# A change to a kernel

A Trainium2 kernel in raw Bass. Each change is traced through the code before it is run; then its result is given, and at the end why.

## The inputs

From the reference program:

~~~python
D_MODEL = 1024
BATCH = 1
SEQ = 1024
DEPTH = 1
MEM_LEN = 256
EPS = 1e-6
NEG = -1e30
MAX_POS_OFFSET = 4096
MLA_HEADS = 4
MLA_NOPE = 64
MLA_ROPE = 32
MLA_V = 64
MLA_Q_RANK = 192
MLA_KV_RANK = 128
MLA_OUT = MLA_HEADS * MLA_V
ROPE_THETA = 10000.0
LRU_WIDTH = 512
LRU_BLOCKS = 8
LRU_BLOCK = LRU_WIDTH // LRU_BLOCKS
CONV_W = 4
LRU_C = 8.0
DIFF_HEADS = 4
DIFF_DK = 32
DIFF_DV = 2 * DIFF_DK
DIFF_QK = DIFF_HEADS * 2 * DIFF_DK
DIFF_OUT = DIFF_HEADS * DIFF_DV
MIX_WIDTH = MLA_OUT + LRU_WIDTH + DIFF_OUT
IN_SPLITS = (
    MLA_Q_RANK,
    MLA_Q_RANK + MLA_KV_RANK,
    MLA_Q_RANK + MLA_KV_RANK + MLA_ROPE,
    MLA_Q_RANK + MLA_KV_RANK + MLA_ROPE + LRU_WIDTH,
    MLA_Q_RANK + MLA_KV_RANK + MLA_ROPE + 2 * LRU_WIDTH,
    MLA_Q_RANK + MLA_KV_RANK + MLA_ROPE + 2 * LRU_WIDTH + DIFF_QK,
    MLA_Q_RANK + MLA_KV_RANK + MLA_ROPE + 2 * LRU_WIDTH + 2 * DIFF_QK,
)
N_BUCKETS = 32
MAX_DIST = 128
CROSS_HEADS = 4
CROSS_DH = D_MODEL // CROSS_HEADS
~~~

The reference program's inputs, by name, type and shape:

~~~text
x: float32 [1, 1024, 1024]
mem: float32 [1, 256, 1024]
positions: int32 [1, 1024]
rel_bias: float32 [32, 4]
norm_mix: float32 [1, 1024]
w_in: float32 [1, 1024, 2144]
mla_q_norm: float32 [1, 192]
mla_w_uq: float32 [1, 192, 384]
mla_kv_norm: float32 [1, 128]
mla_w_ukv: float32 [1, 128, 512]
lru_conv_w: float32 [1, 4, 512]
lru_conv_b: float32 [1, 512]
lru_w_a: float32 [1, 8, 64, 64]
lru_b_a: float32 [1, 8, 64]
lru_w_x: float32 [1, 8, 64, 64]
lru_b_x: float32 [1, 8, 64]
lru_lambda: float32 [1, 512]
diff_lambda: float32 [1, 4, 32]
diff_norm: float32 [1, 64]
out_norm_mla: float32 [1, 256]
out_norm_lru: float32 [1, 512]
w_out: float32 [1, 1024, 1024]
norm_cross: float32 [1, 1024]
norm_mem: float32 [1, 1024]
w_cq: float32 [1, 1024, 1024]
w_ckv: float32 [1, 1024, 2048]
w_co: float32 [1, 1024, 1024]
norm_ffn: float32 [1, 1024]
peer_w_q: float32 [1, 1024, 1024]
peer_keys: float32 [1, 2, 128, 64]
peer_u: float32 [1, 16384, 1024]
peer_v: float32 [1, 16384, 1024]
norm_final: float32 [1024]
~~~

## The kernel

This version passes the check below. Parts that the changes do not touch are left out, as marked.

~~~python
import math
from contextlib import ExitStack
import concourse.bass as bass
import numpy as np
from concourse import mybir
F32 = mybir.dt.float32
I32 = mybir.dt.int32
U32 = mybir.dt.uint32
ALU = mybir.AluOpType
ACT = mybir.ActivationFunctionType
AX_X = mybir.AxisListType.X
P = 128
D = 1024
KT = D // P
SEQ = 1024
NB = SEQ // P
MEM = 256
# ... lines 18 to 20 left out
MLA_H, NOPE, ROPE, MLA_V = 4, 64, 32, 64
Q_RANK, KV_RANK = 192, 128
MLA_SCALE = 1.0 / math.sqrt(NOPE + ROPE)
ROPE_THETA = 10000.0
LRU_W, LRU_G, CONV_W = 512, 64, 4
# ... lines 26 to 30 left out
CROSS_SCALE = 1.0 / math.sqrt(D // CROSS_H)
BUCKETS, MAX_DIST = 32, 128
HEADS, NKEYS, TOPK = 8, 128, 16
# ... lines 34 to 40 stand in the diff
MEM_SLICES = 4 * KT
BLOCK_SLICES = 2 * (IN_TILES + 4 * KT)
IN_SLICES = 2 * IN_TILES
CURVE = 2 * SEQ
# ... lines 45 to 47 left out
COL, N_COLS = {}, 0
# ... lines 49 to 71 left out
def on_vector(j):
    return j % SHARE == SHARE - 1
# ... lines 74 to 180 left out
SCALAR_STOPS = [
# ... lines 182 to 211 left out
    {"latents": (1, 7), "mla_up": (10,), "gates": (14, 18, 20), "mla_0": (28, 30), "mla_1": (30, 30), "mla_2": (32, 32),
     "mla_3": (32, 34), "diff_0": (34, 38, 42), "diff_1": (42, 42, 42), "diff_2": (47, 47, 48), "diff_3": (48, 51, 53),
     "norm_cross": (59,), "cross_q": (59, 60, 67), "cross_scores": (71,), "cross_mix": (73, 73, 74), "norm_ffn": (82,),
     "peer_q": (82, 84, 88), "peer_scores": (90,), "choose_1": (125, 125)},
# ... lines 216 to 218 left out
def pieces(p):
    return [i for i, at in enumerate(MEM_AT) if at == p]
LOOPS = [(1, 2, 2), (2, 3, 3), (3, 4, 4), (4, 5, 5), (5, 6, 6), (6, 7, 7), (7, 8, 8)]
GATE_LAG = 1
DIAG_LAG = STEP + 2
SUM_LAG = STEP + 5
# ... lines 225 to 231 stand in the diff
OUT_STEPS = 9
SUM_AT, SQUARE_AT, SCALE_AT, STORE_AT, HAND_AT = SUM_LAG, SUM_LAG + 1, SUM_LAG + 1, SUM_LAG + 3, SUM_LAG + 5
END = EXPERTS + SUM_LAG
def program(nc, x, wstream, columns, w_uq, w_ukv, w_gates, keys_t, ffn_gain, final_gain, mem, positions, pos_cols,
            rel_bias, diff_lambda, peer_u, peer_v, out):
    with ExitStack() as ctx:
        def sb(name, shape, dt=F32):
            return ctx.enter_context(nc.sbuf_tensor(name, shape, dt))
        def pb(name, cols):
# ... lines 241 to 261 stand in the diff
        x_next = sb("x_next", [P, D])
        x_cur = sb("x_cur", [P, D])
        xs = sb("xs", [P, D])
        hT = sb("hT", [P, KT, P])
        e0 = sb("e0", [P, D])
        e1 = sb("e1", [P, D])
        pT = sb("pT", [P, KT, P])
        bias_t = sb("bias_t", [P, 2, SEQ])
# ... lines 270 to 274 left out
        small = sb("small", [P, 128])
# ... lines 276 to 283 left out
        ids_u = sb("ids_u", [P, EXPERTS], U32)
# ... lines 285 to 288 left out
        coef = acts
        diag = sb("diag", [P, 4, P])
        out_stat = sb("out_stat", [P, 8])
# ... lines 292 to 325 left out
        ps_sum = pb("ps_sum", D)
        ps_p = [pb("ps_p0", 512), pb("ps_p1", 512)]
        ps_s = pb("ps_s", D)
        h_cur = pb("h_cur", D)
# ... lines 330 to 337 left out
        consts_in, g_handed = sem("consts_in"), sem("g_handed")
# ... lines 339 to 353 left out
        handed = sem("handed")
        squared, rooted, scaled, turned, hT_made = (sem(n) for n in ("squared", "rooted", "scaled", "turned", "hT_made"))
        proj_out = [sem(f"proj_out{g}") for g in range(5)]
        lat_sq, lat_sum, lat_n = sem("lat_sq"), sem("lat_sum"), sem("lat_n")
        up_q, up_k, up_v, q_swap, q_nope, q_rope, k_rope, kv_out = (sem(n) for n in (
# ... lines 359 to 367 left out
        c_ps, c_max, c_exp, c_norm, c_turned, c_pT, co_ps, co_out = (sem(n) for n in (
            "c_ps", "c_max", "c_exp", "c_norm", "c_turned", "c_pT", "co_ps", "co_out"))
# ... lines 370 to 378 stand in the diff
        fin_sum, fin_sq, fin_made, fin_stored = sem("fin_sum"), sem("fin_sq"), sem("fin_made"), sem("fin_stored")
        class Steps:
# ... lines 381 to 392 left out
        def ge(eng, semaphore, value):
            if isinstance(value, int) and value <= 0:
                return
            eng.wait_ge(semaphore, value)
# ... lines 397 to 439 left out
        def stages(front, last=False):
            return {n: f for n, f in front.items() if n not in FIRST_STAGES and not (last and n in NEXT_STAGES)}
        def row_of(bp, p, lag):
            j = p - lag
# ... lines 444 to 449 stand in the diff
        def key_tiles(b):
            return 2 if isinstance(b, int) and b == 0 else wide[0]
        def turn_groups(b):
            n = key_tiles(b)
            half = (n + 1) // 2 if n <= 4 else 4
            return [(0, half, ps_p[1][:, :]), (half, n, ps_s[:, HALF:] if n <= 4 else ps_p[1][:, :])]
        def wait_more(eng, semaphore, waited, n):
            eng.wait_ge(semaphore, eng.snap(waited) + n)
            eng.reg_add(waited, waited, n)
        block = ctx.enter_context(nc.Block())
        @block.sync
        def _(sp):
# ... lines 462 to 476 left out
            sp.dma_start(table[:, :], rel_bias.partition_broadcast(P)).then_inc(rows_in, 16)
            sp.dma_start(g_cur[:, 0:4 * DK], diff_lambda.partition_broadcast(P)).then_inc(rows_in, 16)
# ... lines 479 to 482 left out
            sp.dma_start(rows[:, 11, :].bitcast(I32), positions.partition_broadcast(P)).then_inc(pos_in, 16)
            sp.dma_start(pos_i[:, :], pos_cols).then_inc(pos_in, 16)
            sp.dma_start(wuq[:, 0, :], w_uq[:, 0, :]).then_inc(consts_in, 16)
            sp.dma_start(wuq[0:Q_RANK - P, 1, :], w_uq[0:Q_RANK - P, 1, :]).then_inc(consts_in, 16)
# ... lines 487 to 493 stand in the diff
                for c in range(2):
                    sp.wait_ge(pre["rope_done"], c + 1)
                    for a in range(4):
                        sp.dma_start(rope_d[c, :, a * 256:(a + 1) * 256], (cosines, sines)[c][a * ROPE:(a + 1) * ROPE, :])\
# ... lines 498 to 504 left out
            def store_rows():
# ... lines 506 to 511 left out
                with sp.Else():
                    for reg, value in ((row_at, P), (col_at, 0), (row_step, P), (col_step, 0)):
                        sp.reg_mov(reg, value)
                    with sp.Fori(0, NB) as b:
                        for h in range(DIFF_H + 1):
                            sp.wait_ge(ones_made, 1)
                            sp.wait_ge(pre["band"], b * (DIFF_H + 1) + (h + 1))
                            sp.dma_start(bias_rows[h, bass.ds(b * P + P, P), 0:SEQ], rows[:, h, :]).then_inc(pre["stored"], 16)
                    sp.wait_ge(pre["stored"], 16 * (NB + 1) * (DIFF_H + 1))
# ... lines 521 to 525 left out
            def load_bias(b, h):
                turn = (h + 1) % (DIFF_H + 1)
                at, left = sp.snap(row_at, min_val=0, max_val=SEQ), sp.snap(col_at, min_val=0, max_val=SEQ)
# ... lines 529 to 539 left out
            def load_x(b):
                sp.wait_ge(ones_made, 1)
                ge(sp, bias_used, b * (DIFF_H + 1) - 1)
                sp.dma_start(x_in[:, :], x[bass.ds(b * P, P), :]).then_inc(x_landed, 16)
            def load_rope(b):
# ... lines 545 to 547 left out
                sp.dma_start(rope_t[NOPE:NOPE + ROPE, :, :],
                             rope_d[:, :, bass.ds(b * P, P)].rearrange("c r t -> r c t")).then_inc(rope_landed, 16)
# ... lines 550 to 554 left out
            front = {n: (lambda b, r=r: front_loads(b, per_tile * r[0], per_tile * r[1])) for n, r in w_at.items()}
# ... lines 556 to 589 left out
            front["project_3"], front["project_4"], front["mix_out"], front["cross_q"] = project_3, project_4, mix_out, cross_q
            for h in range(1, DIFF_H):
                front[f"diff_{h - 1}"] = lambda b, h=h: load_bias(b, h)
            mask_tiles = [2]
            def first_next(b):
                sp.wait_ge(first_packed, 16 * IN_TILES)
                front_loads(1, 0, per_tile * 3)
# ... lines 597 to 603 stand in the diff
            for first, last, wide[0] in LOOPS:
                mask_tiles[0] = max(n for f, _, n in LOOPS if f <= last)
                if first == NB - 1:
                    front["cross_q"] = lambda b: front_loads(b, per_tile * 25, per_tile * 33)
                with sp.Fori(first, last) as b:
                    pace.run(stages(front, last=first == NB - 1), b)
            sp.wait_ge(fin_stored, 16 * NB)
        @block.gpsimd
        def _(pool):
# ... lines 613 to 625 left out
            for t in (k_mla[:, :, P:], k_diff[:, :, P:], v_mla[:, 1:, :], v_diff[:, 1:, :]):
                pool.memset(t, 0.0).then_inc(cleared, 1)
# ... lines 628 to 663 stand in the diff
                wait()
                for j, start in enumerate(bucket_starts()):
# ... lines 666 to 676 left out
            with pool.Else():
# ... lines 678 to 693 left out
                pool.iota(ahead.bitcast(I32), [[1, SEQ]], base=0, channel_multiplier=-1).then_inc(ahead_made, 1)
# ... lines 695 to 715 left out
            pool.nop()
            pool.wait_ge(pre["rope_stored"], 128)
            pool.wait_ge(pre["stored"], 16 * (DIFF_H + 1))
# ... lines 719 to 727 stand in the diff
                if n % 2 == 0:
                    pe.wait_ge(w_landed[slot_of(n)], 16 * landings(n))
                return w_ring[:, slot_of(n), n % 2 * HALF:(n % 2 + 1) * HALF]
# ... lines 731 to 745 left out
            def mem_piece(i):
                if i == 0:
                    pe.wait_ge(pre["memT"], 2 * MT)
                if i < 2 * KT:
                    f, half = i // 2, i % 2
                    if f >= 4 and f % 2 == 0 and half == 0:
                        pe.wait_ge(pre["k_out"], f // 2 - 1)
                    w = mem_slice(i).rearrange("p (k c) -> p k c", k=4)
                    at = (f // 2) % 2 * HALF + (f % 2) * MEM
# ... lines 755 to 757 left out
                else:
                    n, kt = divmod(i - 2 * KT, KT)
                    if kt == 0:
                        pe.wait_ge(pre["v_out"], 2) if n else pe.wait_ge(pre["k_out"], 4)
# ... lines 762 to 773 left out
            def turn_scaled(b):
                pace.part(0.6)
                pe.wait_ge(scaled, b + 1)
                for g in range(2):
                    turn_half(feat_a, g)
# ... lines 779 to 790 left out
            def project(b, g, first, n):
                for i in range(n):
# ... lines 793 to 798 left out
                    if g < 4:
                        col_tile(b, first + i, dst)
                    else:
                        for half in range(2):
                            w = block_slice(b, 2 * (first + i) + half).rearrange("p (k c) -> p k c", k=4)
                            for k in range(4):
# ... lines 805 to 812 stand in the diff
                pe.matmul(ps_lat[:, P:2 * P], ones[:, :], sq[:, 2, :], start=True, stop=True).then_inc(lat_sum, 1)
            def mla_up(b):
                pe.wait_ge(lat_n, b + 1)
                pe.wait_ge(proj_out[3], b + 1)
                for h in range(MLA_H):
                    dst = ps_p[1][:, h * P:(h + 1) * P]
                    pe.matmul(dst, wuq[:, 0, h * P:(h + 1) * P], latent_n[:, 0, :], start=True, stop=False)
                    ins = pe.matmul(dst, wuq[0:64, 1, h * P:(h + 1) * P], latent_n[0:64, 1, :], start=False, stop=True)
                ins.then_inc(up_q, 1)
                pe.wait_ge(proj_out[4], b + 1)
                for h in range(MLA_H):
                    ins = pe.matmul(ps_p[0][0:NOPE, h * P:(h + 1) * P], wukv[:, 0, h * NOPE:(h + 1) * NOPE], latent_n[:, 2, :],
                                    start=True, stop=True)
                ins.then_inc(up_k, 1)
                pe.matmul(ps_up, latent_n[:, 2, :], wukv[:, 1, :], start=True, stop=True).then_inc(up_v, 1)
            def gates(b):
                pace.part(0.1)
                pe.wait_ge(conv_done, b + 1)
                pe.wait_ge(kv_out, 2 * b + 2)
# ... lines 832 to 869 left out
            def mla(b, h):
                if h == 0:
                    pe.wait_ge(q_nope, b + 1)
# ... lines 873 to 878 stand in the diff
                if h == 0:
                    pe.wait_ge(lru_done, b + 1)
# ... lines 881 to 902 left out
            def row_product(b, first, lhs, norm, made, count):
                for n in range(2):
                    for kt in range(KT):
# ... lines 906 to 912 left out
                        pe.matmul(ps_s[:, n * 512:(n + 1) * 512], lhs[:, kt, :], w, start=(kt == 0), stop=(kt == KT - 1)).then_inc(w_used, 1)
# ... lines 914 to 951 left out
            def peer_scores(b):
                pe.wait_ge(q_out, 4 * b + 4)
                for g in range(2):
                    pe.wait_ge(out_added, 4 * b + 4)
                    if g:
                        pe.wait_ge(k_out, 2 * b + 1)
                    for h in range(4):
                        ins = pe.matmul(ps_s[:, h * 2 * NKEYS:(h + 1) * 2 * NKEYS], feat_q[:, 4 * g + h, :], keys[:, :],
                                        start=True, stop=True)
                    ins.then_inc(k_ps, 1)
            front = {
                "norm_mix": turn_scaled, "latents": latents, "mla_up": mla_up, "gates": gates, "recur": recur,
# ... lines 964 to 966 left out
                "peer_scores": peer_scores,
            }
# ... lines 969 to 975 stand in the diff
            def add_row(bp, p):
                bp, j = row_of(bp, p, SUM_LAG)
# ... lines 978 to 988 stand in the diff
            pe.wait_ge(ones_made, 1)
            pe.wait_ge(consts_made, 3)
# ... lines 991 to 996 left out
            def first_up():
                pe.wait_ge(consts_in, 96)
                mla_up(0)
            def first_mla():
                pe.wait_ge(cleared, 6)
                mla(0, 0)
            pace = Pace(add_row, opening, TENSOR_STOPS)
# ... lines 1004 to 1012 stand in the diff
        def _(act):
            def copy(dst, src, scale=1.0):
                return act.activation(dst, src, ACT.Copy, scale=scale)
            def square_x(b, n):
# ... lines 1017 to 1020 left out
                act.activation((xs if n else e1)[:, :], (x_next if n else x_in)[:, :], ACT.Square, accum_out=small[:, n:n + 1]).then_inc(squared, 1)
            def square_mem():
                for t in range(MT):
# ... lines 1024 to 1026 left out
                    act.activation(pT[:, :, :].rearrange("p a b -> p (a b)"), mem_x[t][:, :], ACT.Square,
                                   accum_out=small[:, 122 + t:123 + t]).then_inc(pre["square"], 1)
            def out_curves():
                act.wait_ge(pre["curve_ps"], 1)
                for h in range(DIFF_H):
                    copy(curve[h][:, 0:near], bc(h_cur[:, h * P:h * P + 1], [P, near]))
                    copy(curve[h][:, near:SEQ], h_cur[:, h * P:(h + 1) * P]).then_inc(pre["curve"], 1)
            def early_exps():
                act.wait_ge(pre["abs"], 1)
                act.activation(small[:, 12:12 + LT], small[:, 8:8 + LT], ACT.Exp, scale=-1.0).then_inc(pre["exp"], 1)
                act.wait_ge(pre["lamsum"], 1)
                act.activation(lam_t[:, 2:4], lam_t[:, 0:2], ACT.Exp).then_inc(pre["lamexp"], 1)
            def spread_angles():
                act.wait_ge(cols_in, 16)
                at, own = slice(COL["freq"], COL["freq"] + 2), slice(NOPE, NOPE + ROPE)
                for a in (0, 1, 3):
                    copy(cols[a * ROPE:(a + 1) * ROPE, at], cols[own, at]).then_inc(pre["spread"], 1)
            def rope_sines():
                for c, t in enumerate((cosines, sines)):
# ... lines 1046 to 1048 left out
                    if c == 0:
                        act.nop().then_inc(pre["rope_done"], 1)
                    else:
                        act.activation(t, t, ACT.Copy, scale=col("sign")).then_inc(pre["rope_done"], 1)
            def opening(p):
                for i in pieces(p - 1):
                    i += 1
                    if i <= 2 * KT and i % 4 == 0:
                        f = i // 4 - 1
                        act.wait_ge(w_used, IN_SLICES + 4 * (f + 1))
                        copy(mem_k[:, 2 * f:2 * f + 2, :].rearrange("p a b -> p (a b)"), ps_sum[:, f % 2 * HALF:(f % 2 + 1) * HALF])\
                            .then_inc(pre["k_out"], 1)
                    elif i in (3 * KT, 4 * KT):
                        n = i // KT - 3
                        act.wait_ge(w_used, IN_SLICES + 2 * KT + KT * (n + 1))
                        for t in range(MT):
                            copy(mem_v[:, t, n * 512:(n + 1) * 512], ps_sum[:, t * 512:(t + 1) * 512]).then_inc(pre["v_out"], 1)
            def project_0(b):
# ... lines 1067 to 1069 left out
                copy(k_swap[NOPE:NOPE + ROPE, :], ps_p[0][96:128, P:2 * P]).then_inc(proj_out[0], 1)
            def project_1(b):
# ... lines 1072 to 1074 left out
                copy(k_diff[:, :, bass.ds(b * P, P)], ps_p[1][:, 2 * P:4 * P].rearrange("p (a t) -> p a t", a=2)).then_inc(proj_out[1], 1)
# ... lines 1076 to 1084 left out
            def project_4(b):
                pace.part(1)
                act.wait_ge(w_used, products(b, 34))
                copy(v_diff[:, bass.ds(b, 1), :].rearrange("p a c -> p (a c)"), ps_p[0][:, 0:2 * P]).then_inc(proj_out[4], 1)
            def mla_up(b):
                act.wait_ge(up_q, b + 1)
                copy(e1[NOPE:NOPE + ROPE, 0:512], ps_p[1][96:128, :]).then_inc(q_swap, 1)
                copy(q_mla[0:NOPE, :, :].rearrange("p a t -> p (a t)"), ps_p[1][0:NOPE, :], MLA_SCALE).then_inc(q_nope, 1)
                act.wait_ge(up_k, b + 1)
                copy(k_mla[0:NOPE, :, bass.ds(b * P, P)], ps_p[0][0:NOPE, :].rearrange("p (a t) -> p a t", a=MLA_H)).then_inc(kv_out, 1)
                act.wait_ge(up_v, b + 1)
                copy(v_mla[:, bass.ds(b, 1), :].rearrange("p a c -> p (a c)"), ps_up).then_inc(kv_out, 1)
# ... lines 1097 to 1115 left out
            def exp_scores(b, n, buf):
                act.wait_ge(s_max, 12 * b + n + 1)
                keys_n = key_tiles(b) * P
                act.activation(buf[:, 0:keys_n], buf[:, 0:keys_n], ACT.Exp, bias=small[:, 32 + n:33 + n],
                               accum_out=small[:, 48 + n:49 + n]).then_inc(s_exp, 1)
# ... lines 1121 to 1155 left out
            def peer_scores(b):
                act.wait_ge(rooted, b + 1)
                for g in range(2):
                    act.wait_ge(k_ps, 2 * b + g + 1)
                    copy((e0, e1)[g][:, :], ps_s[:, :], small[:, 105:106]).then_inc(k_out, 1)
# ... lines 1161 to 1164 left out
            front = {
# ... lines 1166 to 1169 left out
                "peer_scores": peer_scores, "choose_1": choose,
# ... lines 1171 to 1173 left out
            for h in range(4):
                front[f"mla_{h}"] = lambda b, h=h: mla(b, h)
                front[f"diff_{h}"] = lambda b, h=h: diff(b, h)
# ... lines 1177 to 1183 stand in the diff
                if ends_block(bp, p, STORE_AT):
                    store_out(bp - 1)
                bp, j = row_of(bp, p, DIAG_LAG)
                if j is not None and not on_vector(j):
                    n = sum_index(j)
                    if j % STEP == 0:
                        act.wait_ge(coef_made, bp * STEPS + (j // STEP + 1))
                    act.wait_ge(v_used, bp * SUM_ROWS + (n + SUM_SLOTS - 3))
                    act.activation(diag[:, n % 4, :], ident[:, :], ACT.Copy, scale=coef[:, j:j + 1]).then_inc(diag_made, 1)
# ... lines 1193 to 1196 left out
            def store_out(bp):
                act.wait_ge(ones_made, 1)
                act.wait_ge(fin_made, bp + 1)
                act.dma_start(out[bass.ds(bp * P, P), :], x_cur[:, :]).then_inc(fin_stored, 16)
# ... lines 1201 to 1226 left out
        def _(dve):
# ... lines 1228 to 1252 left out
            def first_columns():
                dve.memset(ones[:, :], 1.0).then_inc(ones_made, 1)
# ... lines 1255 to 1273 left out
            def scale_mem():
                for t in range(MT):
# ... lines 1276 to 1278 left out
                    dve.tensor_scalar(mem_x[t][:, :], mem_x[t][:, :], small[:, 125:126], None, ALU.mult).then_inc(pre["xs"], 1)
# ... lines 1280 to 1287 left out
            def positions_read():
# ... lines 1289 to 1292 left out
                dve.wait_ge(pre["spread"], 3)
# ... lines 1294 to 1297 left out
                for c, t in enumerate((cosines, sines)):
# ... lines 1299 to 1308 left out
                    dve.nop().then_inc(pre["rope_arg"], 1)
# ... lines 1310 to 1313 left out
                dve.nop().then_inc(pre["flag"], 1)
# ... lines 1315 to 1324 left out
            def decays():
# ... lines 1326 to 1341 left out
                dve.nop().then_inc(pre["decays"], 1)
# ... lines 1343 to 1346 left out
            def copy_x(b):
                dve.tensor_copy(x_next[:, :], x_in[:, :]).then_inc(x_copied, 1)
            def scale_x(b):
                ge(dve, k_ps, 2 * b)
                dve.tensor_scalar(feat_a[:, :], x_in[:, :], small[:, 7:8], None, ALU.mult).then_inc(scaled, 1)
# ... lines 1352 to 1358 left out
            def next_norm(b):
# ... lines 1360 to 1367 left out
            def norm(b, n):
# ... lines 1369 to 1371 left out
                if n == 2:
                    dve.nop().then_inc(rooted, 1)
            def latents(b):
# ... lines 1375 to 1385 left out
                dve.scalar_tensor_tensor(latent_n[:, 2, :], latent[:, 2, :], col("kvn"), pT[:, 6, :], ALU.mult, ALU.mult)\
                   .then_inc(lat_n, 1)
            def mla_up(b):
                rr = slice(NOPE, NOPE + ROPE)
                dve.wait_ge(rope_landed, 16 * b + 16)
                steps.note(dve.tensor_tensor(pT[rr, 3, :], latent[rr, 1, :], rope_t[rr, 0, :], ALU.mult))
                run(dve.tensor_tensor(pT[rr, 4, :], k_swap[rr, :], rope_t[rr, 1, :], ALU.mult))
                dve.tensor_tensor(k_mla[rr, :, bass.ds(b * P, P)], bc(pT[rr, 3:4, :], [ROPE, MLA_H, P]),
                                  bc(pT[rr, 4:5, :], [ROPE, MLA_H, P]), ALU.add).then_inc(k_rope, 1)
                cos, sin = (bc(rope_t[rr, c:c + 1, :], [ROPE, MLA_H, P]) for c in range(2))
                straight = e1[rr, 512:1024].rearrange("p (a t) -> p a t", a=MLA_H)
                swapped = e1[rr, 0:512].rearrange("p (a t) -> p a t", a=MLA_H)
                dve.wait_ge(up_q, b + 1)
                steps.note(dve.scalar_tensor_tensor(straight, ps_p[1][rr, :].rearrange("p (a t) -> p a t", a=MLA_H), MLA_SCALE, cos,
                                                    ALU.mult, ALU.mult))
                dve.wait_ge(q_swap, b + 1)
                run(dve.scalar_tensor_tensor(swapped, swapped, MLA_SCALE, sin, ALU.mult, ALU.mult))
                dve.tensor_tensor(q_mla[rr, :, :], straight, swapped, ALU.add).then_inc(q_rope, 1)
# ... lines 1404 to 1442 left out
            def masked_max(b, n, buf, bias):
# ... lines 1444 to 1447 left out
                dve.tensor_scalar(small[:, 32 + n:33 + n], small[:, 16 + n:17 + n], -1.0, None, ALU.mult).then_inc(s_max, 1)
            def mla(b, h):
# ... lines 1450 to 1455 left out
                if h == MLA_H - 2:
                    dve.nop().then_inc(bias_used, 1)
            def diff(b, h):
# ... lines 1459 to 1466 left out
                dve.nop().then_inc(bias_used, 1)
# ... lines 1468 to 1475 left out
            def join(b):
# ... lines 1477 to 1495 left out
                dve.tensor_tensor(o, o, bc(small[:, 96:100].unsqueeze(2), [P, DIFF_H, DV]), ALU.mult).then_inc(y_made, 1)
# ... lines 1497 to 1502 left out
            def add_out(b, first, norm):
                for n in range(2):
# ... lines 1505 to 1508 left out
                    dve.wait_ge(w_used, products(b, first + KT * (n + 1)))
                    dve.tensor_tensor(x_next[:, n * 512:(n + 1) * 512], x_next[:, n * 512:(n + 1) * 512],
                                      ps_s[:, n * 512:(n + 1) * 512], ALU.add).then_inc(out_added, 1)
            def cross_scores(b):
                dve.wait_ge(c_ps, b + 1)
                run(dve.tensor_reduce(small[:, 60:64], ps_s[:, :].rearrange("p (h m) -> p h m", h=CROSS_H), AX_X, ALU.max))
                dve.tensor_scalar(small[:, 64:68], small[:, 60:64], small[:, 5:6], -1.0, ALU.mult, ALU.mult).then_inc(c_max, 1)
# ... lines 1516 to 1523 left out
            def top16(values, indices, sources, share0, share1):
                n = len(sources)
                for first in (0, 8):
# ... lines 1527 to 1529 left out
                    for v, s in zip(values, sources):
                        dve.max(v[:, first:first + 8], s).then_inc(top_step, 1)
                    part(1)
                    wait_more(dve, top_step, top_waited, n)
                    for v, i, s in zip(values, indices, sources):
                        dve.max_index(i[:, first:first + 8], v[:, first:first + 8], s).then_inc(top_step, 1)
                        if first == 0:
                            dve.match_replace(s, v[:, 0:8], s, -3.0e38).then_inc(top_step, 1)
                    wait_more(dve, top_step, top_waited, 2 * n if first == 0 else n)
            def top(b, g):
                pace.part(0.2)
                wait_more(dve, k_out, keys_waited, 1)
                at = range(8 * g, 8 * g + 8)
                top16([top_v[:, a, :] for a in at], [top_i[:, a, :] for a in at],
                      [(e0, e1)[g][:, k * NKEYS:(k + 1) * NKEYS] for k in range(8)], 0.2, 1.0)
            def choose(b, g):
# ... lines 1546 to 1553 left out
                for i0, i1, n in ((0, NEAR, TOPK), (NEAR, TOPK, NEAR)):
                    at, shape = NEAR * i0 * (TOPK // NEAR), [P, 4, i1 - i0, n]
# ... lines 1556 to 1589 left out
                run(dve.tensor_reduce(small[:, 106:106 + HEADS], g3, AX_X, ALU.add))
                run(dve.reciprocal(small[:, 114:114 + HEADS], small[:, 106:106 + HEADS]))
                run(dve.tensor_tensor(g3, g3, bc(small[:, 114:114 + HEADS].unsqueeze(2), [P, HEADS, TOPK]), ALU.mult))
            def hand_first_ids(b):
                if not (isinstance(b, int) and b == 0):
                    dve.wait_ge(v_used, (b - 1) * SUM_ROWS + (sum_index(FIRST) + SUM_SLOTS))
                dve.tensor_copy(ids_u[:, 0:FIRST], ids_next[:, 0:FIRST]).then_inc(ids_handed, 1)
# ... lines 1597 to 1605 stand in the diff
                ge(dve, coef_made, b * STEPS)
                dve.tensor_copy(g_cur[:, :], g_next[:, :]).then_inc(g_handed, 1)
            def hand_last_ids(b):
                dve.tensor_copy(ids_v[:, FIRST:], ids_u[:, FIRST:]).then_inc(v_ids_handed, 1)
            def hand_x(b):
                ge(dve, fin_stored, 16 * b)
                dve.tensor_copy(x_cur[:, :], x_next[:, :]).then_inc(x_handed, 1)
                dve.wait_ge(x_handed, b + 1)
            front = {
                "norm_mix": lambda b: first_norm(), "latents": latents, "mla_up": mla_up, "conv": conv, "gates": gates,
                "next_square": lambda b: root_x(b + 1, 0, 7), "next_norm": lambda b: next_norm(b + 1),
# ... lines 1617 to 1619 left out
                "choose_0": lambda b: choose(b, 0), "choose_1": lambda b: choose(b, 1),
            }
            for h in range(4):
# ... lines 1623 to 1630 stand in the diff
                    multiply_row(bp, p)
                if ends_block(bp, p, SUM_AT):
# ... lines 1633 to 1637 left out
                    hand_x(bp)
                if p == HAND_AT and not (isinstance(bp, int) and bp == NB - 1):
# ... lines 1640 to 1649 stand in the diff
                    s = last // STEP
                    dve.wait_ge(acts_made, at * STEPS + s + 1)
                    if s == 0:
                        dve.wait_ge(g_handed, at + 1)
                    a = slice(s * STEP, (s + 1) * STEP)
                    dve.tensor_tensor(coef[:, a], g_cur[:, a], acts[:, a], ALU.mult).then_inc(coef_made, 1)
                    if s == STEPS - 1 and p < EXPERTS:
# ... lines 1657 to 1674 stand in the diff
                positions_read()
                gain_mem()
# ... lines 1677 to 1682 left out
            pace.run(front | {"latents": lambda b: first_latents()}, 0)
# ... lines 1684 to 1701 left out
def kernel(x, mem, positions, rel_bias, norm_mix, w_in, mla_q_norm, mla_w_uq, mla_kv_norm, mla_w_ukv, lru_conv_w, lru_conv_b,
# ... lines 1703 to 1715 left out
    at = np.cumsum([0, Q_RANK, KV_RANK, ROPE, LRU_W, LRU_W, 256, 256, 256])
# ... lines 1717 to 1722 left out
    def put(name, a, rows=P):
# ... lines 1724 to 1752 left out
    ins = {
        "x": A(x)[0], "wstream": wstream, "columns": columns, "w_uq": w_uq, "w_ukv": w_ukv, "w_gates": w_gates, "keys_t": keys_t,
        "ffn_gain": A(norm_ffn)[0], "final_gain": A(norm_final), "mem": A(mem)[0], "positions": A(positions)[0],
        "pos_cols": A(positions)[0].reshape(NB, P).T,
        "rel_bias": A(rel_bias).reshape(-1), "diff_lambda": A(diff_lambda)[0].reshape(-1), "peer_u": A(peer_u)[0],
        "peer_v": A(peer_v)[0],
    }
    ins = {k: np.ascontiguousarray(v) for k, v in ins.items()}
# ... lines 1761 to 1766 left out
~~~

## The check

Each version is built for the chip and then run in the instruction-level simulator with its race detector on. The run must end, and the outputs must be finite and agree with the reference within bounds. A version can fail by a data race, a semaphore race, a deadlock, NaN or inf, wrong values, a read of memory that it has not written, or a refusal by the build. The simulator fills memory that was never written with NaN and refuses most reads of bytes that still belong to an earlier tile.

## Change 1, to the kernel above

~~~diff
--- before.py
+++ after.py
@@ -34,7 +34,8 @@
 EXPERTS = HEADS * TOPK
 HALF = 512
 W_RING = 4
-G_RING = 8
+U_RING = 9
+V_RING = 9
 STEP = 8
 STEPS = EXPERTS // STEP
 IN_TILES = 17
@@ -225,7 +226,8 @@
 GATHER_LAG = STEP + 4
 SHARE = 8
 SUM_ROWS = EXPERTS - EXPERTS // SHARE
-SUM_SLOTS = G_RING - G_RING // SHARE
+SUM_SLOTS = 7
+ADD_SLOTS = 1
 FIRST = EXPERTS // 2
 NEAR = 4
 PAIRS = NEAR * TOPK + (TOPK - NEAR) * NEAR
@@ -241,21 +243,21 @@
             return ctx.enter_context(nc.psum_tensor(name, [P, cols], F32))
         def sem(name):
             return ctx.enter_context(nc.semaphore(name))
-        rows = sb("rows", [P, 2 * G_RING, D])
-        u_rows, v_rows = rows[:, 0:G_RING, :], rows[:, G_RING:2 * G_RING, :]
+        rows = sb("rows", [P, U_RING + V_RING, D])
+        u_rows, v_rows = rows[:, 0:U_RING, :], rows[:, U_RING:U_RING + V_RING, :]
         w_ring = sb("w_ring", [P, W_RING, 2 * HALF])
         ident = sb("ident", [P, P])
         ones = sb("ones", [P, P])
         cols = sb("cols", [P, N_COLS])
-        ffn_row = sb("ffn_row", [P, D])
-        gain_row = sb("gain_row", [P, D])
         wuq = sb("wuq", [P, 2, MLA_H * P])
         wukv = sb("wukv", [P, 2, MLA_H * NOPE])
         wgate = sb("wgate", [P, 2, LT, P])
         keys = sb("keys", [P, 2 * NKEYS])
         mem_k = sb("mem_k", [P, KT, MEM])
         mem_v = sb("mem_v", [P, MT, D])
-        k_mla = sb("k_mla", [NOPE + ROPE, MLA_H, SEQ])
+        k_lines = sb("k_lines", [P, MLA_H, SEQ])
+        k_mla = k_lines[0:NOPE + ROPE, :, :]
+        ffn_line, gain_line = k_lines[96:97, 0, :], k_lines[96:97, 1, :]
         v_mla = sb("v_mla", [P, NB, MLA_H * MLA_V])
         k_diff = sb("k_diff", [P, 2, SEQ])
         v_diff = sb("v_diff", [P, NB, DIFF_H * DV])
@@ -370,9 +372,10 @@
         k_ps, k_out = sem("key_ps"), sem("key_out")
         g_arg, g_exp = sem("g_arg"), sem("g_exp")
         x_copied, gain_landed = sem("x_copied"), sem("gain_landed")
+        ffn_spread, gain_spread = sem("ffn_spread"), sem("gain_spread")
         x_handed, ids_handed, v_ids_handed = sem("x_handed"), sem("ids_handed"), sem("v_ids_handed")
-        u_landed = [sem(f"u_landed{i}") for i in range(G_RING)]
-        v_landed = [sem(f"v_landed{i}") for i in range(G_RING)]
+        u_landed = [sem(f"u_landed{i}") for i in range(U_RING)]
+        v_landed = [sem(f"v_landed{i}") for i in range(V_RING)]
         u_used, v_used = sem("u_used"), sem("v_used")
         v_added = sem("v_added")
         acts_made, coef_made, diag_made = sem("acts_made"), sem("coef_made"), sem("diag_made")
@@ -444,6 +447,10 @@
             if j >= 0:
                 return (bp, j) if j < EXPERTS else (bp, None)
             return (bp, None) if isinstance(bp, int) and bp == 0 else (bp - 1, j + EXPERTS)
+        def row_slot(b, j, ring):
+            return (b * EXPERTS + j) % ring
+        def row_landings(b, j, ring):
+            return 16 * ((b * EXPERTS + j) // ring + 1)
         def ends_block(bp, p, at):
             return p == at and not (isinstance(bp, int) and bp == 0)
         wide = [NB]
@@ -487,7 +494,8 @@
             sp.dma_start(wukv[:, :, :], w_ukv).then_inc(consts_in, 16)
             sp.dma_start(wgate[:, :, :, :], w_gates).then_inc(consts_in, 16)
             sp.dma_start(keys[:, :], keys_t).then_inc(consts_in, 16)
-            sp.dma_start(ffn_row[:, :], ffn_gain.partition_broadcast(P)).then_inc(consts_in, 16)
+            sp.dma_start(ffn_line, ffn_gain.partition_broadcast(1)).then_inc(consts_in, 16)
+            sp.dma_start(gain_line, final_gain.partition_broadcast(1)).then_inc(gain_landed, 16)
             jumps = sp.alloc_register("jumps_sp")
             row_at, col_at, row_step, col_step = (sp.alloc_register(n) for n in ("row_at", "col_at", "row_step", "col_step"))
             def store_rope():
@@ -597,7 +605,6 @@
             pace = Pace(None, opening)
             pace.run(front | {"cross_scores": lambda b: pack(MEM_SLICES, MEM_SLICES + CROSS_PACKS),
                               "top_0": lambda b: pack(MEM_SLICES + CROSS_PACKS, BLOCK_SLICES // 2), "next_0": first_next}, 0)
-            sp.dma_start(gain_row[:, :], final_gain.partition_broadcast(P)).then_inc(gain_landed, 16)
             pace = Pace(None)
             front["latents"] = lambda b: load_bias(b, 0)
             sp.wait_ge(rest_packed, 16 * (BLOCK_SLICES // 2 - IN_TILES))
@@ -628,36 +635,41 @@
             pool.memset(curve[DIFF_H][:, 0:SEQ], 0.0).then_inc(pre["blank"], 1)
             for h in range(DIFF_H, -1, -1):
                 pool.memset(curve[h][:, SEQ:CURVE], NEG).then_inc(pre["blank"], 1)
-            waited = dict.fromkeys((u_used, v_used, v_added, ids_handed, v_ids_handed), 0)
+            waited = dict.fromkeys((u_used, ids_handed, v_ids_handed), 0)
             def wait_next(semaphore):
                 waited[semaphore] += 1
                 pool.wait_ge(semaphore, waited[semaphore])
-            def gather_u(j):
+            def gather_u(b, j):
                 wait_next(u_used)
-                pool.indirect_dma_start(u_rows[:, j % G_RING, :], None, peer_u,
-                                        bass.IndirectOffsetOnAxis(ap=ids_u[:, j:j + 1], axis=0)).then_inc(u_landed[j % G_RING], 16)
-            def gather_v(j):
-                if on_vector(j):
-                    wait_next(v_added)
-                else:
-                    wait_next(v_used)
+                slot = row_slot(b, j, U_RING)
+                pool.indirect_dma_start(u_rows[:, slot, :], None, peer_u,
+                                        bass.IndirectOffsetOnAxis(ap=ids_u[:, j:j + 1], axis=0)).then_inc(u_landed[slot], 16)
+            def gather_v(b, j):
+                slot = row_slot(b, j, V_RING)
+                before = b * EXPERTS + j - V_RING
+                if before >= 0:
+                    added = before // SHARE + (1 if on_vector(before % EXPERTS) else 0)
+                    if on_vector(before % EXPERTS):
+                        pool.wait_ge(v_added, ADD_SLOTS + added)
+                    else:
+                        pool.wait_ge(v_used, SUM_SLOTS + before + 1 - added)
                 ids = ids_u if j < FIRST else ids_v
-                pool.indirect_dma_start(v_rows[:, j % G_RING, :], None, peer_v,
-                                        bass.IndirectOffsetOnAxis(ap=ids[:, j:j + 1], axis=0)).then_inc(v_landed[j % G_RING], 16)
-            def retrieve(more):
+                pool.indirect_dma_start(v_rows[:, slot, :], None, peer_v,
+                                        bass.IndirectOffsetOnAxis(ap=ids[:, j:j + 1], axis=0)).then_inc(v_landed[slot], 16)
+            def retrieve(b, more):
                 for i in range(GATHER_LAG, EXPERTS):
                     if i == FIRST:
                         wait_next(ids_handed)
-                    gather_u(i)
+                    gather_u(b, i)
                     if i - GATHER_LAG == FIRST:
                         wait_next(v_ids_handed)
-                    gather_v(i - GATHER_LAG)
+                    gather_v(b, i - GATHER_LAG)
                 for k in range(GATHER_LAG):
                     if more and k == 0:
                         wait_next(ids_handed)
                     if more:
-                        gather_u(k)
-                    gather_v(EXPERTS - GATHER_LAG + k)
+                        gather_u(b + 1, k)
+                    gather_v(b, EXPERTS - GATHER_LAG + k)
             def bias_of(add, wait, dist, mask, dst, heads):
                 for d, h in zip(dst, heads):
                     add(pool.tensor_scalar(d, dist, 0.0, table[:, h:h + 1], ALU.mult, ALU.add))
@@ -719,9 +731,9 @@
             pool.wait_ge(pre["v_out"], 4)
             wait_next(ids_handed)
             for k in range(GATHER_LAG):
-                gather_u(k)
+                gather_u(0, k)
             for b in range(NB):
-                retrieve(more=b < NB - 1)
+                retrieve(b, more=b < NB - 1)
         @block.tensor
         def _(pe):
             def slice_of(n):
@@ -805,8 +817,33 @@
                                 kt = 4 * half + k
                                 ins = pe.matmul(dst, hT[:, kt, :], w[:, k, :], start=(kt == 0), stop=(kt == KT - 1))
                             ins.then_inc(w_used, 1)
+            def spread(line, signal):
+                for c in range(2):
+                    ins = pe.matmul(ps_s[:, c * HALF:(c + 1) * HALF], ones[96:97, :], line[:, c * HALF:(c + 1) * HALF],
+                                    start=True, stop=True)
+                ins.then_inc(signal, 1)
+            def spread_ffn(b):
+                if isinstance(b, int) and b == 0:
+                    pe.wait_ge(consts_in, 96)
+                pe.wait_ge(k_out, 2 * b + 2)
+                spread(ffn_line, ffn_spread)
+            def spread_gain(b):
+                pe.wait_ge(gain_landed, 16)
+                pe.wait_ge(kv_out, 2 * b + 2)
+                pe.wait_ge(lat_n, b + 1)
+                spread(gain_line, gain_spread)
+            def later_norm(b):
+                spread_ffn(b)
+                turn_scaled(b + 1)
+            def last_scores(b):
+                peer_scores(b)
+                spread_ffn(b)
+            def later_up(b):
+                mla_up(b)
+                spread_gain(b)
             def latents(b):
                 pe.wait_ge(lat_sq, b + 1)
+                ge(pe, handed, b)
                 sq = pT
                 pe.matmul(ps_lat[:, 0:P], ones[:, :], sq[:, 0, :], start=True, stop=False)
                 pe.matmul(ps_lat[:, 0:P], ones[0:64, :], sq[0:64, 1, :], start=False, stop=True)
@@ -873,6 +910,7 @@
                     pe.wait_ge(q_rope, b + 1)
                     pe.wait_ge(k_rope, b + 1)
                     pe.wait_ge(kv_out, 2 * b + 2)
+                    ge(pe, fin_made, b - 1)
                     scores(b, 0)
                 scores(b, h + 1)
                 pace.part(0.4)
@@ -969,7 +1007,7 @@
             for g, (first, n) in enumerate([(0, 3), (3, 4), (7, 4), (11, 4), (15, 2)]):
                 front[f"project_{g}"] = lambda b, g=g, first=first, n=n: project(b, g, first, n)
                 front[f"next_{g}"] = lambda b, g=g, first=first, n=n: project(b + 1, g, first, n)
-            front["next_norm"] = lambda b: turn_scaled(b + 1)
+            front["next_norm"] = later_norm
             for h in range(4):
                 front[f"mla_{h}"] = lambda b, h=h: mla(b, h)
                 front[f"diff_{h}"] = lambda b, h=h: diff(b, h)
@@ -978,11 +1016,12 @@
                 if j is not None and not on_vector(j):
                     n = sum_index(j)
                     pe.wait_ge(diag_made, bp * SUM_ROWS + n + 1)
-                    pe.wait_ge(v_landed[j % G_RING], bp * (16 * EXPERTS // G_RING) + 16 * (j // G_RING + 1))
+                    slot = row_slot(bp, j, V_RING)
+                    pe.wait_ge(v_landed[slot], row_landings(bp, j, V_RING))
                     if j == 0:
                         ge(pe, fin_sum, bp)
                     for c in range(2):
-                        ins = pe.matmul(ps_sum[:, c * 512:(c + 1) * 512], diag[:, n % 4, :], v_rows[:, j % G_RING, c * 512:(c + 1) * 512],
+                        ins = pe.matmul(ps_sum[:, c * 512:(c + 1) * 512], diag[:, n % 4, :], v_rows[:, slot, c * 512:(c + 1) * 512],
                                         start=(n == 0), stop=(n == SUM_ROWS - 1), skip_group_check=True)
                     ins.then_inc(v_used, 1)
             pe.nop().then_inc(v_used, SUM_SLOTS)
@@ -1004,9 +1043,15 @@
             pace.run(front | {"project_0": lambda b: first_project(), "project_1": lambda b: second_project(),
                               "mla_up": lambda b: first_up(), "mla_0": lambda b: first_mla()}, 0)
             for pace.body, (first, last, wide[0]) in enumerate(LOOPS):
+                if first == 2:
+                    front["mla_up"] = later_up
+                if first == NB - 1:
+                    front["peer_scores"] = last_scores
                 with pe.Fori(first, last) as b:
                     pace.start(b - 1)
                     pace.run(stages(front, last=first == NB - 1), b)
+            pe.wait_ge(handed, NB)
+            spread(gain_line, gain_spread)
             pace.start(NB - 1)
             pace.to(END)
         @block.scalar
@@ -1177,7 +1222,7 @@
             def position(bp, p):
                 if p % STEP == STEP - 1 and p < EXPERTS:
                     s = p // STEP
-                    act.wait_ge(u_used, bp * EXPERTS + (G_RING + (s + 1) * STEP))
+                    act.wait_ge(u_used, bp * EXPERTS + (U_RING + (s + 1) * STEP))
                     act.activation(acts[:, s * STEP:(s + 1) * STEP], dots[:, s * STEP:(s + 1) * STEP], ACT.Gelu).then_inc(acts_made, 1)
                 if ends_block(bp, p, SQUARE_AT):
                     square_out(bp - 1)
@@ -1597,9 +1642,10 @@
             def hand_ids(b):
                 if isinstance(b, int) and b == 0:
                     dve.wait_ge(consts_in, 96)
-                dve.wait_ge(u_used, b * EXPERTS + G_RING)
+                dve.wait_ge(u_used, b * EXPERTS + U_RING)
                 dve.tensor_copy(ids_u[:, FIRST:], ids_next[:, FIRST:]).then_inc(ids_handed, 1)
-                dve.scalar_tensor_tensor(h_cur[:, :], x_next[:, :], small[:, 105:106], ffn_row[:, :], ALU.mult, ALU.mult)\
+                dve.wait_ge(ffn_spread, b + 1)
+                dve.scalar_tensor_tensor(h_cur[:, :], x_next[:, :], small[:, 105:106], ps_s[:, :], ALU.mult, ALU.mult)\
                    .then_inc(handed, 1)
                 dve.wait_ge(handed, b + 1)
             def hand_gates(b):
@@ -1623,8 +1669,9 @@
                 front[f"mla_{h}"] = lambda b, h=h: mla(b, h)
                 front[f"diff_{h}"] = lambda b, h=h: diff(b, h)
             def multiply_row(bp, p):
-                dve.wait_ge(u_landed[p % G_RING], bp * (16 * EXPERTS // G_RING) + 16 * (p // G_RING + 1))
-                row = u_rows[:, p % G_RING, :]
+                slot = row_slot(bp, p, U_RING)
+                dve.wait_ge(u_landed[slot], row_landings(bp, p, U_RING))
+                row = u_rows[:, slot, :]
                 dve.tensor_tensor_reduce(row, h_cur[:, :], row, 1.0, 0.0, ALU.mult, ALU.add, dots[:, p:p + 1]).then_inc(u_used, 1)
             def position(bp, p):
                 if p < EXPERTS:
@@ -1640,10 +1687,11 @@
                     copy_x(bp + 1)
                 at, j = row_of(bp, p, SUM_LAG)
                 if j is not None and on_vector(j):
-                    dve.wait_ge(v_landed[j % G_RING], at * (16 * EXPERTS // G_RING) + 16 * (j // G_RING + 1))
-                    dve.wait_ge(v_added, at * (EXPERTS // SHARE) + (j + G_RING) // SHARE)
+                    slot = row_slot(at, j, V_RING)
+                    dve.wait_ge(v_landed[slot], row_landings(at, j, V_RING))
+                    dve.wait_ge(v_added, at * (EXPERTS // SHARE) + j // SHARE + ADD_SLOTS)
                     dve.wait_ge(coef_made, at * STEPS + (j // STEP + 1))
-                    dve.scalar_tensor_tensor(x_cur[:, :], v_rows[:, j % G_RING, :], coef[:, j:j + 1], x_cur[:, :], ALU.mult, ALU.add)\
+                    dve.scalar_tensor_tensor(x_cur[:, :], v_rows[:, slot, :], coef[:, j:j + 1], x_cur[:, :], ALU.mult, ALU.add)\
                        .then_inc(v_added, 1)
                 at, last = row_of(bp, p, GATE_LAG + 1)
                 if last is not None and last % STEP == STEP - 1:
@@ -1657,18 +1705,18 @@
                         hand_gates(bp)
             def sum_out(bp):
                 dve.wait_ge(v_used, bp * SUM_ROWS + (SUM_ROWS + SUM_SLOTS))
-                dve.wait_ge(v_added, bp * (EXPERTS // SHARE) + (EXPERTS + G_RING) // SHARE)
+                dve.wait_ge(v_added, bp * (EXPERTS // SHARE) + EXPERTS // SHARE + ADD_SLOTS)
                 dve.tensor_tensor(x_cur[:, :], x_cur[:, :], ps_sum[:, :], ALU.add).then_inc(fin_sum, 1)
             def scale_out(bp):
                 dve.wait_ge(fin_sq, bp + 1)
                 out_steps.start(bp * OUT_STEPS)
                 rsqrt_mean(out_stat[:, 2:3], out_stat[:, 0:1], out_stat[:, 1:2], out_stat[:, 3:4], out_run)
                 assert out_steps.n == OUT_STEPS
-                dve.wait_ge(gain_landed, 16)
-                dve.scalar_tensor_tensor(x_cur[:, :], x_cur[:, :], out_stat[:, 2:3], gain_row[:, :], ALU.mult, ALU.mult)\
+                dve.wait_ge(gain_spread, min(bp, NB - 2) + 1)
+                dve.scalar_tensor_tensor(x_cur[:, :], x_cur[:, :], out_stat[:, 2:3], ps_s[:, :], ALU.mult, ALU.mult)\
                    .then_inc(fin_made, 1)
-            dve.nop().then_inc(u_used, G_RING)
-            dve.nop().then_inc(v_added, G_RING // SHARE)
+            dve.nop().then_inc(u_used, U_RING)
+            dve.nop().then_inc(v_added, ADD_SLOTS)
             def first_latents():
                 buckets()
                 scale_mem()
~~~

### Trace

1. The diff in order.
   - Constants: `U_RING` and `V_RING` are 9, `SUM_SLOTS` stays 7, `ADD_SLOTS` is 1.
   - SBUF: `rows` has 18 rows. `ffn_row` and `gain_row` go. `k_lines` covers 128 partitions, with `ffn_line` and `gain_line` on partition 96.
   - Semaphores: `ffn_spread`, `gain_spread`, and one more landing semaphore per ring.
   - Helpers `row_slot` and `row_landings`. The gain loads on SP become one row each.
   - Pool: gathers take `b`, and v gathers use absolute waits.
   - PE: `spread` writes `ps_s`, with new waits on `handed` and `fin_made`.
   - ACT: the gelu wait uses `U_RING`.
   - DVE: both gain products read `ps_s`, and the ring waits follow the new rings.

2. Space. Two removed [P, 1024] fp32 buffers free 8192 bytes per partition and two new rows take 8192. `k_mla` already reserved its bytes on all partitions. The sum is unchanged.

3. Could K-cache traffic overwrite the gain lines? `k_mla = k_lines[0:NOPE + ROPE, :, :]` is partitions 0..95. The Pool memset and the writes at `[0:NOPE]` and `rr` stay below 96. The lines are written only by the SP DMAs. `consts_in` gets six increments of 16, which is 96, and `spread_ffn(0)` waits for 96. `gain_landed` reaches 16 and is waited for.

4. Operand rules. `ones[96:97, :]` and the line both start at partition 96 with K=1. Each output is 512 fp32, one bank, with start and stop set. The DVE products read `x_next` or `x_cur` from SBUF and `ps_s` from PSUM: one PSUM tensor input each, as the Trainium skill's PSUM page allows. The output `h_cur` is fp32.

5. U ring. The nop gives 9. The nth gather waits for n; gather 10 reuses slot 0 and needs 9+1. `hand_ids(b)` waits `128b+9`, so every earlier row is multiplied. The gelu wait in block 0 at s=0 is 17, which is 9+8. Block 1 row 0 has slot 128%9=2 and landing 16*(128//9+1)=240. Slot 2 has earlier rows 2, 11, ..., 119, which are 14 landings, and this is the 15th: 240.

6. V ring. Row 9 reuses row 0: added=0, so the wait is 7+1=8. Row 16 reuses row 7, a vector row: added=1, so `v_added` must be 2, its initial 1 plus that add. Row 17 reuses row 8: added=1, so `v_used` is 7+8=15, for rows 0..6 and 8. The last global row, 1023, reuses 1014 (1014%8=6): added=126, and the wait is 7+1015-126=896. The sum rows through 1014 number 889, plus 7 gives 896. DVE's wait `j//8+1` gives 1 at j=7, and `sum_out` needs 17 for block 0. ACT's diag wait keeps its 7.

7. The first nine v gathers wait for nothing. Do they hit setup data in `rows`, such as `rows[:, 11, :]`? The first eight removed waits were met by initial nops, which guard no data; the ninth guarded the reuse of slot 0 in the ring of 8. Pool still waits for `rope_stored`, `stored`, `v_out` and `ids_handed`, the last coming after block 0's scoring. The old slots already covered rows 0..15; rows 16 and 17 are new.

8. Gather lag. Pool issues u(i), then v(i-12). DVE at p needs v(p-13), issued after u(p-1), which needs row p-10 multiplied. v(p-13) reuses v(p-22), added at position p-9. Nothing waits on its own future.

9. FFN spread. `k_out` at 2b+2 means ACT has read both score groups from `ps_s`. Could `next_norm` come before `peer_scores` on PE, so that this wait never passes? `scale_x(b+1)` already waits `k_ps` at 2b+2, and PE's `turn_scaled(b+1)` waits for that result; the passing order must put the scores first. PE issues the spread before `turn_scaled`, so DVE's `ffn_spread` wait depends on no later DVE work. The next writer of `ps_s` appears to be `latents(b+1)`, and it waits `handed` at b+1. `turn_half`'s bank is left out; `turn_scaled` never waited on `k_out`, so a destination in `ps_s` would already have raced. The last block uses `last_scores`, which makes `ffn_spread` 8.

10. Gain spread counts. `later_up` starts at b=2. Front b runs positions of block b-1, and position 14 there scales block b-2. Front 2 spreads 1 and `scale_out(0)` waits 1. Front 7 spreads 6 and `scale_out(5)` waits 6. After the loops `handed` is 8 and the spread gives 7; `scale_out(6)` and `scale_out(7)` both wait 7, and nothing printed rewrites `ps_s` afterwards.

11. Does DVE block at position 14 before PE can spread? It first waits `fin_sq`, made by ACT at position 14. ACT's stops put `mla_up` at 10 and `gates` at 14, so `fin_sq` already follows ACT's `mla_up`, hence `kv_out` and `lat_n`. PE needs only those and the landed line. No cycle is added.

12. Is the spread gain overwritten before `scale_out`? `scores(b,0)` is preceded by `ge(pe, fin_made, b - 1)`, and front b makes exactly that count. Gates run between; their banks are left out. `mla` waits `lru_done` between the first scores and the later `ps_p[1]` work, which makes gates in `ps_p` likely. On DVE, ACT's gelu at position 15 during the gates stage requires DVE past 14, so DVE does not sit in its own `mla_0` first.

13. `v_landed[slot]` and `min(bp, NB - 2)` need `b` to be a Python integer. PE and DVE get `b` from `Fori`. Every `LOOPS` entry is a single trip, (1,2) to (7,8), so each value is fixed at build. Whether `Fori` or the left-out `Pace` yields an integer is not shown. A register value would stop the build at the list index. This stays open.

14. Weighing. Counts, ring reuse and lifetimes all agree. The riskiest new access is the gain kept in `ps_s` across `gates`, closed by the `fin_made` wait before `scores(b, 0)`. The residual risk is the unseen integer form of `b`, a refusal if anything. The forecast is a pass.

Verdict before the run: it passes the check (chance of passing: 77 in 100).

### Result

The version passed the check. It also gave the right result on a Trainium2 chip.

## Why change 1 passed

A near version deadlocked:

~~~text
DeadlockException: Deadlock detected!
simulate(): machine quiescent with 17 timeline(s) still parked — deadlock:
  Core 0: DVE waits for PE, PE waits for DVE.
  The program has branches, so an instruction said to be still to come may never run.
  Core 0: DVE is stuck at I-23867 (RegisterAlu, just before kernel.py:1490): s_ps (Sem184)
~~~

From that version to this one:

~~~diff
--- before.py
+++ after.py
@@ -911,5 +911,5 @@
                     pe.wait_ge(k_rope, b + 1)
                     pe.wait_ge(kv_out, 2 * b + 2)
-                    ge(pe, fin_made, b)
+                    ge(pe, fin_made, b - 1)
                     scores(b, 0)
                 scores(b, h + 1)
@@ -1043,6 +1043,7 @@
             pace.run(front | {"project_0": lambda b: first_project(), "project_1": lambda b: second_project(),
                               "mla_up": lambda b: first_up(), "mla_0": lambda b: first_mla()}, 0)
-            front["mla_up"] = later_up
             for pace.body, (first, last, wide[0]) in enumerate(LOOPS):
+                if first == 2:
+                    front["mla_up"] = later_up
                 if first == NB - 1:
                     front["peer_scores"] = last_scores
@@ -1712,5 +1713,5 @@
                 rsqrt_mean(out_stat[:, 2:3], out_stat[:, 0:1], out_stat[:, 1:2], out_stat[:, 3:4], out_run)
                 assert out_steps.n == OUT_STEPS
-                dve.wait_ge(gain_spread, bp + 1)
+                dve.wait_ge(gain_spread, min(bp, NB - 2) + 1)
                 dve.scalar_tensor_tensor(x_cur[:, :], x_cur[:, :], out_stat[:, 2:3], ps_s[:, :], ALU.mult, ALU.mult)\
                    .then_inc(fin_made, 1)
~~~

The easiest place to break is the gain held in `ps_s`: PE must not overwrite it before DVE reads it, and must not wait for a read from a later front. A block's scaling comes late. In loop front b, `pace.start(b - 1)` runs positions of block b-1, and `ends_block` at `SCALE_AT` = 14 finishes block b-2. `fin_made` therefore reaches b-1 in front b. `ge(pe, fin_made, b - 1)` asks for exactly that before `scores(b, 0)`.

The near version asked for b. In front 1 it needed `fin_made` 1, but `scale_out(0)` belongs to front 2. DVE was parked on `s_ps`, which PE's scores feed. The message names that DVE wait and the DVE/PE cycle; PE's instruction and b = 1 are likely, not printed.

The other edits pair signals. With `later_up` from front 2, fronts 2 to 7 give `gain_spread` 1 to 6, and `scale_out(0)` to `scale_out(5)` wait 1 to 6. The tail spread gives 7, the cap `min(bp, NB - 2) + 1` for blocks 6 and 7. Starting at front 1, `bp + 1` would be met one spread early in fronts 2 to 7; that fault alone was not run.

The deciding rule, a wait must not need an increment its own progress holds back, comes from the code and the message.

The trace in hindsight. The forecast was right. Steps 10 and 12 decided it: front b scales block b-2, the spread counts match, and `fin_made` b-1 is what front b makes. Step 12 names the line the near version had wrong, though not the deadlock a count of b would cause.

Some rest on left-out lines. Step 9 infers the stage order, the bank of `turn_half` and the place of `ps_lat`. Step 11 credits the printed stops to ACT, though the lines between `SCALAR_STOPS` and that table are left out. Step 12 infers the gate banks.

The pass settles step 13: the block numbers served as list indices and in `min`. It also speaks for the inferred orders of steps 9, 11 and 12 in this run.

To carry over. When a broadcast operand moves into a shared PSUM buffer in a software-pipelined loop, work out which front consumes each block, then match both the ready count and the release count to that front, first loop front and tail included.
